# A change to a kernel

A Trainium2 kernel in raw Bass. Each change is traced through the code before it is run; then its result is given, and at the end why.

## The inputs

From the reference program:

~~~python
D_MODEL = 1024
BATCH = 1
SEQ = 512
DEPTH = 2
MLA_HEADS = 8
MLA_NOPE = 64
MLA_ROPE = 32
MLA_V = 64
MLA_Q_RANK = 256
MLA_KV_RANK = 128
ROPE_BASE = 10000.0
Q_BLOCK = 128
POS_MAX_OFFSET = 4096
MLSTM_HEADS = 4
MLSTM_DH = 64
MLSTM_CHUNK = 64
M_INIT = -1e30
SSD_HEADS = 4
SSD_HEADDIM = 64
SSD_GROUPS = 2
SSD_HPG = SSD_HEADS // SSD_GROUPS
SSD_STATE = 128
SSD_CONV = 5
SSD_CHUNK = 128
MLA_OUT = MLA_HEADS * MLA_V
MLSTM_W = MLSTM_HEADS * MLSTM_DH
SSD_INNER = SSD_HEADS * SSD_HEADDIM
MIX_WIDTH = MLA_OUT + MLSTM_W + SSD_INNER
SSD_CONV_DIM = SSD_INNER + 2 * SSD_GROUPS * SSD_STATE
IN_SIZES = (MLA_Q_RANK, MLA_KV_RANK, MLA_ROPE,
            MLSTM_W, MLSTM_W, MLSTM_W, MLSTM_W, 4 * MLSTM_HEADS,
            SSD_INNER, SSD_CONV_DIM, 2 * SSD_HEADS)
IN_WIDTH = sum(IN_SIZES)
N_GROUPS = 4
EXPERTS_PER_GROUP = 4
N_EXPERTS = N_GROUPS * EXPERTS_PER_GROUP
TOP_K = 2
D_EXPERT = 256
DEEPNORM_ALPHA = (2 * DEPTH) ** 0.25
DEEPNORM_BETA = (8 * DEPTH) ** -0.25
def setup_inputs(seed=0):
    out = dict(first_inputs(seed))
    for name, value in second_inputs(seed + 1).items():
        if name != "x":
            out[name + "_2"] = value
    return out
def setup_inputs(seed=0):
    import zlib
    import numpy as np
    out = dict(_drawn_inputs(seed))
    spreads = {}
    factors = {'mla_q_norm': 8.0,
     'mla_kv_norm': 8.0,
     'mlstm_norm': 8.0,
     'ssd_conv_b': 5.749,
     'ssd_d': 8.0,
     'ssd_norm': 6.686,
     'router_group_b': 7.279,
     'router_expert_b': 8.0,
     'norm_mix_w_2': 3.586,
     'gdn_norm_w_2': 17.921,
     'lru_conv_b_2': 8.977,
     'lru_gate_a_b_2': 198.424,
     'lru_gate_x_b_2': 53.082,
     'norm_mlp_w_2': 11.393,
     'final_norm_w_2': 22.054}
    for name, (base, spread) in spreads.items():
        noise = np.random.default_rng([zlib.crc32(name.encode()), seed]).standard_normal(out[name].shape)
        drawn = base * np.exp(spread * noise) if base else spread * noise
        out[name] = __import__('jax').numpy.asarray(drawn.astype(out[name].dtype))
    for name, factor in factors.items():
        out[name] = (out[name] * factor).astype(out[name].dtype)
    return out
~~~

## The kernel

This version passes the check below. Parts that the changes do not touch are left out, as marked.

~~~python
import math
from contextlib import ExitStack, contextmanager
import numpy as np
import concourse.bass as bass
from concourse import mybir
F32 = mybir.dt.float32
F32R = mybir.dt.float32r
I32 = mybir.dt.int32
ALU = mybir.AluOpType
ACT = mybir.ActivationFunctionType
AX = mybir.AxisListType
P = 128
S = 512
NT = S // P
D = 1024
KD = D // P
# ... lines 17 to 19 left out
HEADS, NOPE, ROPE, VD = 8, 64, 32, 64
# ... lines 21 to 24 left out
C_QN, C_KVN, C_CW, C_CB, C_DS, C_SN, C_SGN, C_SB, C_AL, C_IB, C_MN, C_N = 0, 2, 3, 33, 39, 41, 43, 44, 45, 46, 47, 49
R_RB, R_L1, R_L2, R_N = 0, 20, 20 + 2 * D, 20 + 4 * D
A_DUP, A_PERM, A_SELR, A_BD, A_N = 0, 64, 192, 704, 832
GR = 40
TERMS = ((0, 0), (0, 1), (1, 0))
class Chain:
    def __init__(self, eng, sem):
        self.eng, self.sem, self.n = eng, sem, 0
    def __call__(self, ins):
        ins.then_inc(self.sem, 1)
        self.n += 1
        self.eng.wait_ge(self.sem, self.n)
@contextmanager
def stage(nc, name, *names):
    with ExitStack() as ctx:
        sems = [ctx.enter_context(nc.semaphore(n)) for n in names]
        with nc.Block(f"{name}_{nc.next_id()}", no_gpsimd_drain=True) as block:
            yield block, sems
        nums = [s.num for s in sems]
        nc.all_engine_barrier(sems_to_clear=range(min(nums), max(nums) + 1))
def rms_parts(act, link, outs, variances, scales, eps, done):
    for out, var, scale in zip(outs, variances, scales):
        link(act.activation(out, var, ACT.Ln, scale=scale, bias=eps))
    for out in outs:
        act.activation(out, out, ACT.Exp, scale=-0.5).then_inc(done, 1)
# ... lines 50 to 53 left out
def constants(nc, m, consts_dram, pos_dram):
    with stage(nc, "constants", "pool_step", "const_in", "pos_in", "dve_step", "angle", "sine", "table", "placed") as (block, sems):
        pool_step, const_in, pos_in, dve_step, angle, sine, table, placed = sems
        @block.sync
        def _(sp):
            sp.dma_start(m.X[:, :, :], m.x_dram.rearrange("(t p) d -> p t d", p=P)).then_inc(const_in, 16)
            sp.dma_start(m.CC[:, :], consts_dram).then_inc(const_in, 16)
            sp.dma_start(m.AUX[:, :], m.d["aux"]).then_inc(const_in, 16)
# ... lines 62 to 78 left out
        def _(dve):
# ... lines 80 to 96 left out
            link(dve.tensor_scalar(m.TAB[r, :], k, m.CC[r, 3:4], None, ALU.mult))
# ... lines 98 to 100 left out
            link(dve.tensor_scalar(m.TAB[:, :], m.TAB[:, :], SCALE, None, ALU.mult))
        @block.tensor
        def _(pe):
            pe.wait_ge(const_in, 48)
            pe.wait_ge(table, 1)
            pe.matmul(m.ps[0][:, :], m.AUX[64:128, A_PERM:A_PERM + P], m.TAB[64:128, :], start=True, stop=True).then_inc(placed, 1)
        @block.scalar
        def _(act):
            act.dma_start(m.posi[:, :], pos_dram.to_broadcast([P, S])).then_inc(pos_in, 16)
            act.wait_ge(angle, 1)
            act.activation(m.kk[64:128, :], m.ang[64:128, :], ACT.Sin).then_inc(sine, 1)
def transpose_stage(nc, m, XS=None, loads=None, params=None):
    with stage(nc, "transpose_stage", "transposed", "xt_act", "xt_dve", "param_in") as (block, (transposed, xt_act, xt_dve, param_in)):
# ... lines 114 to 128 left out
        def _(act):
            chunks = range(KD) if XS else range(0, KD, 2)
            for k in chunks:
                act.wait_ge(transposed, k + 1)
                act.copy(XS[:, 0, k, :] if XS else m.XT[:, k, :], m.ps[k][:, :]).then_inc(xt_act, 1)
            act.wait_ge(xt_act, len(chunks))
        @block.vector
        def _(dve):
            if XS:
                for k in range(KD):
                    dve.wait_ge(xt_act, k + 1)
                    dve.tensor_tensor(XS[:, 1, k, :], m.ps[k][:, :], XS[:, 0, k, :].bitcast(F32), ALU.subtract).then_inc(xt_dve, 1)
                dve.wait_ge(xt_dve, KD)
            else:
                for k in range(1, KD, 2):
# ... lines 144 to 158 stand in the diff
        def _(sp):
            for i in range(4, NB):
                sp.wait_ge(w_low, i - 3)
                sp.dma_start(m.raw[:, i % 4, :], m.d["w_in"][bass.ds(layer, 1), i].rearrange("a p n -> p (a n)")).then_inc(m.raw_in[i % 4], 16)
            sp.wait_ge(w_low, NB - 2)
            sp.dma_start(m.w_mla, m.d["w_mla"][bass.ds(layer, 1)].rearrange("a p n -> p (a n)")).then_inc(m.mla_in, 16)
        @block.tensor
        def _(pe):
            for i in range(9):
                pe.wait_ge(w_low, i + 1)
                for g in (2 * i, 2 * i + 1):
                    if g >= 8:
                        pe.wait_ge(home, g - 7)
                    step = 0
                    for k in range(KD):
                        at = k * 256 + g % 2 * P
                        for hw, hx in TERMS:
                            last = pe.matmul(m.ps[g % 8][:, :], WS[:, i % 2, hw, at:at + P], XS[:, hx, k, :], start=(step == 0), stop=(step == 3 * KD - 1))
                            step += 1
                    last.then_inc(unit_done, 1)
            pe.wait_ge(home, GT - 7)
            pe.wait_ge(rows_ready, 1)
            for n, rows in enumerate((FS, SP)):
                for t in range(NT):
# ... lines 183 to 188 stand in the diff
                for t in range(NT):
                    last = pe.transpose(m.ps[(XN + c) % 8][:, t * P:(t + 1) * P], mx.XC[:, c, t * P:(t + 1) * P], m.ident[:, :])
                last.then_inc(unit_done, 1)
# ... lines 192 to 202 stand in the diff
        @block.scalar
        def _(act):
            link = Chain(act, act_step)
            for i in range(NB):
                act.wait_ge(m.raw_in[i % 4], 16 * (i // 4 + 1))
                if i >= 2:
                    act.wait_ge(unit_done, 2 * (i - 1))
                act.copy(WS[:, i % 2, 0, :], m.raw[:, i % 4, :]).then_inc(w_high, 1)
                if i == 2:
                    act.wait_ge(home, 2)
                    link(act.activation(mx.CO[R, 0:1], m.CP[R, C_AL:C_AL + 1], ACT.Exp))
                    link(act.mul(mx.CO[R, 0:1], mx.CO[R, 0:1], -1.0))
                    link(act.activation(mx.CO[R, 1:2], m.CP[R, C_SB:C_SB + 1], ACT.Identity, scale=m.CP[R, C_SGN:C_SGN + 1]))
                    link(act.activation(SC, SC, ACT.Identity, scale=m.CP[R, C_SGN:C_SGN + 1], bias=mx.CO[R, 1:2]))
                    link(act.activation(IG, IG, ACT.Identity, bias=m.CP[R, C_IB:C_IB + 1]))
                    act.sem_inc(biased, 1)
                if i == 4:
                    act.wait_ge(abs_ready, 1)
                    link(act.activation(T1, T1, ACT.Exp))
                    act.activation(T1, T1, ACT.Ln, bias=1.0).then_inc(log_ready, 1)
# ... lines 223 to 237 stand in the diff
            gate = Chain(dve, gate_step)
            def convolve(c):
                for tap in (0, 1, 3, 4, 2):
                    w = m.CP[:, C_CW + 5 * c + tap:C_CW + 5 * c + tap + 1]
# ... lines 242 to 247 left out
            def home_of(g):
                dve.wait_ge(unit_done, g + 1)
                return m.ps[g % 8]
            bank = home_of(0)
            dve.tensor_copy(mx.CQ[:, 2, :], bank[:, :]).then_inc(home, 1)
            bank = home_of(1)
            dve.tensor_copy(SC, bank[R, :])
            dve.tensor_copy(IG, bank[64:64 + GR, :])
            dve.tensor_tensor(mx.KRT[:, :], bank[:, :], m.KTAB[:, :], ALU.mult).then_inc(home, 1)
            for c in range(6):
                g = 2 + c
                bank = home_of(g)
                dve.tensor_copy(mx.XB[:, c, 2:2 + S], bank[:, :]).then_inc(home, 1)
                if c == 0:
                    dve.wait_ge(margins, 2)
                dve.wait_ge(home, g + 1)
# ... lines 264 to 267 left out
                if c == 5:
                    dve.wait_ge(log_ready, 1)
                    dve.wait_ge(cleared, 2)
# ... lines 271 to 274 left out
                    gate(dve.tensor_tensor(FS, IG, CS, ALU.subtract))
                    gate(dve.tensor_tensor_scan(mx.NM[0:8, :], m.zeros[0:8, :], FS[0:8, :], -3e38, ALU.add, ALU.max))
                    gate(dve.tensor_tensor_scan(mx.NM[32:40, ::-1], m.zeros[32:40, ::-1], FS[32:40, ::-1], -3e38, ALU.add, ALU.max))
                    dve.tensor_tensor(mx.EM[R, :], CS, mx.NM[R, :], ALU.add).then_inc(max_ready, 1)
                    gate(dve.tensor_scalar(mx.NM[R, :], mx.NM[R, :], -1.0, None, ALU.mult))
                    dve.sem_inc(rows_ready, 1)
            for n, dst in enumerate([mx.CQ[:, 0, :], mx.CQ[:, 1, :], mx.Z[:, 0, :], mx.Z[:, 1, :], mx.MQ[:, 0, :], mx.MQ[:, 1, :]]):
                bank = home_of(8 + n)
                dve.tensor_copy(dst, bank[:, :]).then_inc(home, 1)
            for c in range(2):
                bank = home_of(14 + c)
                dve.tensor_scalar(mx.MK[:, c, :], bank[:, :], 0.125, None, ALU.mult).then_inc(home, 1)
            for c in range(2):
                bank = home_of(16 + c)
# ... lines 289 to 302 stand in the diff
            pool.memset(mx.NM[R, :], 0.0).then_inc(cleared, 1)
            pool.memset(mx.XB[:, :, 0:2], 0.0).then_inc(margins, 1)
            pool.memset(mx.XB[:, :, 2 + S:4 + S], 0.0).then_inc(margins, 1)
            pool.memset(mx.VX[:, :, :, 0:64], 0.0).then_inc(margins, 1)
            for i in range(NB):
                pool.wait_ge(w_high, i + 1)
                pool.tensor_tensor(WS[:, i % 2, 1, :], m.raw[:, i % 4, :], WS[:, i % 2, 0, :].bitcast(F32), ALU.subtract).then_inc(w_low, 1)
                if i == 0:
                    pool.wait_ge(margins, 3)
                    for h in range(4):
# ... lines 313 to 337 stand in the diff
            sp.wait_ge(rows_out, 16)
            for q in range(2):
                sp.dma_start(m.raw[:, q, :], m.d["w_out"][bass.ds(layer, 1), q].rearrange("a p n -> p (a n)")).then_inc(m.out_in, 16)
        @block.tensor
# ... lines 342 to 372 stand in the diff
                if i >= 2:
                    pe.wait_ge(pt_low, i - 1)
                for k in range(NT):
                    last = pe.transpose(m.ps[4 + i % 2][:, k * P:(k + 1) * P], PR[:, i % 4, k * P:(k + 1) * P], m.ident[:, :])
                last.then_inc(probs_t, 1)
            def values_of(u, ks):
                h, half = divmod(u, 2)
                if ks[0] == 0:
                    pe.wait_ge(pt_low, 2 * u + 2)
                    if u == 0:
                        pe.wait_ge(v_low, NT)
                    if half == 0 and h >= 1:
                        pe.wait_ge(head_home, h)
                n = 0
                for k in ks:
                    for hv, hp in TERMS:
                        last = pe.matmul(O[0:64, half * 256:(half + 1) * 256], a.VS[:, hv, k, h * 64:(h + 1) * 64], a.PT[:, u % 3, hp, k, :],
# ... lines 390 to 406 stand in the diff
                    scores_of(step)
                if 3 <= step < NI + 3:
                    turned(step - 3)
                if step >= 6:
                    u, part = divmod(step - 6, 2)
                    values_of(u, (2 * part, 2 * part + 1))
                if step < NI:
                    if t == 0 and h + 1 < HEADS:
                        query(h + 1)
                    if t == 1 and h + 1 < HEADS:
                        key(h + 1)
                    if h == 0:
# ... lines 419 to 445 stand in the diff
                    i = step - 4
                    act.wait_ge(probs_t, i + 1)
                    u = i // 2
                    if u >= 3:
                        act.wait_ge(pv, 2 * (u - 2))
                    act.copy(a.PT[:, u % 3, 0, :, i % 2 * P:(i % 2 + 1) * P], m.ps[4 + i % 2][:, :].rearrange("p (k n) -> p k n", k=NT)).then_inc(pt_high, 1)
                if step >= 10 and t == 2:
                    hp = (step - 10) // NT
# ... lines 454 to 459 stand in the diff
                    act.activation(PR[:, step % 4, :], m.ps[step % 4][:, :], ACT.Exp, bias=a.NM[:, step % 4:step % 4 + 1],
                                   accum_out=a.SM[:, step % 4:step % 4 + 1]).then_inc(probs, 1)
# ... lines 462 to 500 stand in the diff
                    dve.wait_ge(scores, step + 1)
# ... lines 502 to 521 stand in the diff
                    dve.wait_ge(pt_high, i + 1)
                    if u >= 3:
# ... lines 524 to 543 stand in the diff
    NS = len(streams)
    row_of = [32 * d + h + (4 if kind == "ssd" else 0) for kind, h, d, _ in streams]
    last_of_base = {b: max(s for s, x in enumerate(streams) if x[3] == b) for b in range(6)}
    names = ("dve_step", "row_in0", "row_in1", "row_in2", "row_in3", "row_in4", "row_in5", "row_masked", "decay", "base_done", "weighted", "applied", "num_home", "den_home",
             "inv_den", "spread", "scaled", "h_sum", "mean_done", "centred", "h_squares", "var_done", "log_done", "inv_std", "gained", "y_mlstm",
             "y_gated", "y_squares", "y_sums", "y_log", "y_inv", "y_done")
    with stage(nc, "scans", *names) as (block, sems):
        (dve_step, row_in0, row_in1, row_in2, row_in3, row_in4, row_in5, row_masked, decay, base_done, weighted, applied, num_home, den_home,
         inv_den, spread, scaled, h_sum, mean_done, centred, h_squares, var_done, log_done, inv_std, gained, y_mlstm,
         y_gated, y_squares, y_sums, y_log, y_inv, y_done) = sems
# ... lines 554 to 564 left out
        def _(sp):
            for s in range(NS):
                if s >= RR:
                    sp.wait_ge(decay, 4 * (s - RR + 1))
                sp.dma_start(g.ROW[:, s % RR, :], m.gate_dram[row_of[s]:row_of[s] + 1, :].to_broadcast([P, S])).then_inc(row_in[s % RR], 16)
        @block.gpsimd
        def _(pool):
# ... lines 572 to 586 left out
            for c in range(2):
                pool.wait_ge(gained, c + 1)
                pool.tensor_tensor(m.XT[:, 4 + c, :], g.HS[:, c, :], mx.O[:, c, :], ALU.mult).then_inc(y_mlstm, 1)
            pool.wait_ge(y_mlstm, 2)
        @block.tensor
        def _(pe):
# ... lines 593 to 595 left out
            def spread_of(c):
# ... lines 597 to 600 left out
                for d, bank in enumerate((A, B)):
                    at = A_SELR + (2 * c + d) * P
                    pe.matmul(bank[:, :], m.AUX[0:GR, at:at + P], g.RD[0:GR, :], start=True, stop=True).then_inc(spread, 1)
            def mean_of():
                pe.wait_ge(scaled, 4)
                for c, bank in enumerate((A, B)):
                    pe.wait_ge(h_sum, c + 1)
                    pe.matmul(bank[:, :], m.AUX[:, A_BD:A_BD + P], g.HS[:, c, :], start=True, stop=True).then_inc(mean_done, 1)
            def var_of():
                for c, bank in enumerate((A, B)):
                    pe.wait_ge(h_squares, c + 1)
                    pe.matmul(bank[:, :], m.AUX[:, A_BD:A_BD + P], g.NB[:, c, 0, :], start=True, stop=True).then_inc(var_done, 1)
            def y_sum(c):
# ... lines 614 to 616 left out
                pe.matmul((A, B)[c][:, :], m.ones[:, :], g.YQ[:, c, :], start=True, stop=True).then_inc(y_sums, 1)
# ... lines 618 to 650 left out
        def _(act):
            def number_home(s):
                kind, h, d, b = streams[s]
                act.wait_ge(applied, 4 * s + 4)
                act.copy(g.NB[64 * (h % 2):64 * (h % 2) + 64, h // 2, d, :], m.ps[6 + d][64:128, :]).then_inc(num_home, 1)
            for s, (kind, h, d, b) in enumerate(streams):
                r = row_of[s]
                for j in range(NT):
# ... lines 659 to 665 left out
                    bias = mx.GN[:, 0, j, r:r + 1]
# ... lines 667 to 672 left out
                if s == 13:
                    act.wait_ge(var_done, 2)
                    for c, bank in enumerate((A, B)):
                        act.activation(g.RS[:, c, :], bank[:, :], ACT.Ln, bias=1e-5).then_inc(log_done, 1)
                    act.wait_ge(log_done, 2)
                    for c in range(2):
                        act.activation(g.RS[:, c, :], g.RS[:, c, :], ACT.Exp, scale=-0.5).then_inc(inv_std, 1)
                if s == 14:
                    act.wait_ge(y_sums, 1)
                    act.activation(g.YI[:, 0, :], A[:, :], ACT.Ln, scale=1.0 / P, bias=1e-6).then_inc(y_log, 1)
                    act.wait_ge(y_log, 1)
                    act.activation(g.YI[:, 0, :], g.YI[:, 0, :], ACT.Exp, scale=-0.5).then_inc(y_inv, 1)
# ... lines 685 to 770 left out
        rows_in, raw_in, w_high, w_low, xt_high, xt_low, tile_done, dve_step, var_ready, inv_ready, shift_ready, standard = sems
        at = R_L1
# ... lines 773 to 1142 left out
        rows_in, mix_in0, mix_in1, mix_in2, mix_in3, dve_step, var_ready, inv_ready, shift_ready, standard = sems
        mix_in = (mix_in0, mix_in1, mix_in2, mix_in3)
        at = R_L2
# ... lines 1146 to 1187 left out
def rms_transpose(nc, m, n, XS, gain, extra=None):
# ... lines 1189 to 1228 left out
def in_projection_2(nc, m, b, q):
    names = ("unit_done", "home_act", "home_dve", "w_high", "w_low", "conv_step", "conv_done", "margins",
             "silu_done", "raw0", "raw1", "raw2", "raw3")
    with stage(nc, "in_projection_2", *names) as (block, (unit_done, home_act, home_dve, w_high, w_low, conv_step, conv_done, margins, silu_done, *raw)):
        homes = [q.QB[:, c, 3:3 + S] for c in range(12)] + [b.Z[:, c, :] for c in range(4)]
        homes += [b.LX[:, c, 3:3 + S] for c in range(4)] + [b.LG[:, c, :] for c in range(4)]
        NU = len(homes) + 1
# ... lines 1236 to 1245 left out
        def _(pe):
            for u in range(NU):
# ... lines 1248 to 1252 left out
                width, n = (GR, GR) if u == NU - 1 else (256, P)
# ... lines 1254 to 1316 left out
def gdn_prepare(nc, m, b, q):
    names = ("act_step", "dve_step", "squares", "sums", "logs", "inv", "biased", "abs_ready", "log_ready",
             "rows_a", "rows_b", "rows_c", "rows_t", "conv_step")
    with stage(nc, "gdn_prepare", *names) as (block, sems):
        act_step, dve_step, squares, sums, logs, inv, biased, abs_ready, log_ready, rows_a, rows_b, rows_c, rows_t, conv_step = sems
# ... lines 1322 to 1400 left out
        dve_step, nat_done, nat_home, row_done, row_used, decay, tri_done, tri_home, ready, conv_step, gates_done, soft_step = sems
# ... lines 1402 to 1613 left out
        w_done, w_home, v_done, v_home, o_done, o_home, s_done, s_home, dve_step = sems
# ... lines 1615 to 1670 left out
def gdn_norm(nc, m, b, w):
    with stage(nc, "gdn_norm", "act_step", "dve_step", "squares", "sums", "inv") as (block, sems):
        act_step, dve_step, squares, sums, inv = sems
# ... lines 1674 to 1749 left out
def feed_forward(nc, m, f):
    names = ("raw0", "raw1", "raw2", "raw3", "w_high", "w_low", "block_done", "unit_done", "tile_done", "relu_done", "squared", "u_high", "u_low", "summed")
    QB = 8
    with stage(nc, "feed_forward", *names) as (block, sems):
        raw, (w_high, w_low, block_done, unit_done, tile_done, relu_done, squared, u_high, u_low, summed) = sems[:4], sems[4:]
# ... lines 1755 to 1783 left out
        def _(pe):
            with pe.Fori(0, 2) as two:
                for a in range(2):
                    parts = two * 2 + a
                    mine, other = 4 * a, 4 - 4 * a
                    for q in range(4):
                        pe.wait_ge(w_low, parts * QB + q + 5)
                        for c in range(2):
# ... lines 1792 to 1802 left out
                            last.then_inc(unit_done, 1)
                    for q in range(4, QB):
# ... lines 1805 to 1812 left out
                        for t in range(NT):
                            bank = m.ps[(mine if half else other) + t]
# ... lines 1815 to 1825 left out
        def _(dve):
            dve.sem_inc(summed, 8)
            with dve.Fori(0, 2) as two:
                for a in range(2):
                    parts = two * 2 + a
                    mine, other = 4 * a, 4 - 4 * a
                    for u in range(8):
                        bank = m.ps[mine + u % 4][:, :]
                        dve.wait_ge(unit_done, parts * 8 + u + 1)
                        dve.tensor_scalar(f.SQ[:, u % 2, :], bank, 0.0, None, ALU.max).then_inc(relu_done, 1)
                        dve.wait_ge(relu_done, parts * 8 + u + 1)
                        dve.tensor_tensor(f.SQ[:, u % 2, :], f.SQ[:, u % 2, :], f.SQ[:, u % 2, :], ALU.mult).then_inc(squared, 1)
                        dve.wait_ge(squared, parts * 8 + u + 1)
                        dve.tensor_copy(f.US[:, 0, u, :], f.SQ[:, u % 2, :]).then_inc(u_high, 1)
                        dve.wait_ge(u_high, parts * 8 + u + 1)
                        dve.tensor_tensor(f.US[:, 1, u, :], f.SQ[:, u % 2, :], f.US[:, 0, u, :].bitcast(F32), ALU.subtract).then_inc(u_low, 1)
# ... lines 1842 to 1847 left out
def final_norm(nc, m, n, out):
    names = ("row_in", "act_step", "inv", "dve_step", "finished", "out_done")
    with stage(nc, "final_norm", *names) as (block, (row_in, act_step, inv, dve_step, finished, out_done)):
        @block.sync
        def _(sp):
            sp.dma_start(n.FN[:, :], m.d["final_norm"].to_broadcast([P, D])).then_inc(row_in, 16)
# ... lines 1854 to 1858 left out
        def _(act):
            for t in range(NT):
                act.activation(n.XN[:, t, :], m.X[:, t, :], ACT.Square, accum_out=n.SS[:, t:t + 1]).then_inc(act_step, 1)
            act.wait_ge(act_step, NT)
            act.activation(n.SS[:, :], n.SS[:, :], ACT.Sqrt, scale=1.0 / D, bias=1e-6).then_inc(inv, 1)
# ... lines 1864 to 1872 left out
class Bag:
    pass
def sb(nc, ctx, name, *shape):
    return ctx.enter_context(nc.sbuf_tensor(f"{name}_{nc.next_id()}", list(shape), F32))
def sbr(nc, ctx, name, *shape):
    return ctx.enter_context(nc.sbuf_tensor(f"{name}_{nc.next_id()}", list(shape), F32R))
def build(nc, d, out):
    with ExitStack() as ctx:
        m = Bag()
        m.X = sb(nc, ctx, "X", P, NT, D)
        m.XT = sb(nc, ctx, "XT", P, KD, S)
        m.ident = sb(nc, ctx, "ident", P, P)
        m.ones = sb(nc, ctx, "ones", P, P)
# ... lines 1886 to 1889 left out
        m.TAB = sb(nc, ctx, "TAB", P, S)
        m.KTAB = sb(nc, ctx, "KTAB", P, S)
        m.AUX = sb(nc, ctx, "AUX", P, A_N)
        m.CC = sb(nc, ctx, "CC", P, 8)
        m.CP = sb(nc, ctx, "CP", P, K_N)
# ... lines 1895 to 1901 left out
        m.ps = [ctx.enter_context(nc.psum_tensor(f"bank{i}", [P, S], F32)) for i in range(8)]
        m.raw_in = [ctx.enter_context(nc.semaphore(f"raw_in{i}")) for i in range(4)]
        m.mla_in = ctx.enter_context(nc.semaphore("mla_in"))
        m.out_in = ctx.enter_context(nc.semaphore("out_in"))
        with ExitStack() as c1:
# ... lines 1907 to 1913 left out
            m.w_mla = m.raw[:, 2:4, :].rearrange("p a n -> p (a n)")[:, 0:3072]
            with nc.Fori(0, DEPTH) as layer:
                one = bass.ds(layer, 1)
# ... lines 1917 to 1919 left out
                def layer_params(sp, sem):
                    sp.dma_start(m.CP[:, 0:C_N], d["cols"][one].rearrange("a p n -> p (a n)")).then_inc(sem, 16)
                    sp.dma_start(m.RP[:, :], d["rows"][one, R_RB:R_RB + 20].to_broadcast([P, 20])).then_inc(sem, 16)
                    sp.dma_start(m.WR[:, :, :].rearrange("p k n -> p (k n)"), d["w_router"][one].rearrange("a p n -> p (a n)")).then_inc(sem, 16)
                    return 3
                with ExitStack() as c2:
                    mx = Bag()
                    mx.VX = sb(nc, c2, "VX", P, NT, 4, P)
                    mx.O = sb(nc, c2, "O", P, 2, S)
# ... lines 1929 to 1935 left out
                    mx.CO = sb(nc, c2, "CO", P, 2)
                    mx.GN = sb(nc, c2, "GN", P, 2, NT, GR)
                    mx.XN = sb(nc, c2, "XN", P, NT, 256)
                    with ExitStack() as c3:
# ... lines 1940 to 1954 stand in the diff
                        a.SM = sb(nc, c3, "SM", P, 4)
                        a.RC = sb(nc, c3, "RC", P, 4)
                        mla(nc, m, layer, mx, a)
                    with ExitStack() as c3:
                        g = Bag()
# ... lines 1960 to 1965 left out
                        g.RS = sb(nc, c3, "RS", P, 2, S)
# ... lines 1967 to 1971 left out
                with ExitStack() as c2:
                    ln = Bag()
# ... lines 1974 to 1978 left out
                    with ExitStack() as c3:
                        XS = sbr(nc, c3, "XS", P, 2, KD, S)
                        WS = sbr(nc, c3, "WS", P, 4, 2, KD * 256)
                        norm_stage(nc, m, ln, layer, XS, WS)
                    transpose_stage(nc, m)
                    with ExitStack() as c3:
                        r = Bag()
# ... lines 1986 to 1999 left out
                        r.VAL = sbr(nc, c3, "VAL", P, NT, NE, 2)
                        r.HOT = sbr(nc, c3, "HOT", P, 2, NT, P)
# ... lines 2002 to 2024 left out
        with ExitStack() as c1:
# ... lines 2026 to 2039 left out
            with ExitStack() as c2:
# ... lines 2041 to 2043 left out
                def params(sp, sem):
                    sp.dma_start(m.CP[:, 0:K_N], d["cols_2"]).then_inc(sem, 16)
# ... lines 2046 to 2049 left out
                    n.XN = sb(nc, c3, "XN", P, NT, D)
# ... lines 2051 to 2059 left out
                q.SQ = sb(nc, c2, "SQ", P, 2, S)
                q.RS = sb(nc, c2, "RS", P, 8, S)
# ... lines 2062 to 2079 left out
                w.S = sb(nc, c2, "S", P, GH, P)
# ... lines 2081 to 2104 left out
                n.XN = sb(nc, c2, "XN", P, NT, D)
# ... lines 2106 to 2110 left out
                f.SQ = sb(nc, c2, "SQ", P, 2, S)
# ... lines 2112 to 2114 left out
                n.XN = sb(nc, c2, "XN", P, NT, D)
# ... lines 2116 to 2121 left out
def layer_arrays(i):
# ... lines 2123 to 2141 left out
    w_mla = np.concatenate([tiles(uq), ukv[..., :NOPE].reshape(L, P, 512), ukv[..., NOPE:].reshape(L, P, 512)], -1)
# ... lines 2143 to 2189 left out
        at = slice(64 * half, 64 * half + 64)
# ... lines 2191 to 2233 left out
~~~

## The check

Each version is built for the chip and then run in the instruction-level simulator with its race detector on. The run must end, and the outputs must be finite and agree with the reference within bounds. A version can fail by a data race, a semaphore race, a deadlock, NaN or inf, wrong values, a read of memory that it has not written, or a refusal by the build. The simulator fills memory that was never written with NaN and refuses most reads of bytes that still belong to an earlier tile.

## Change 1, to the kernel above

~~~diff
--- before.py
+++ after.py
@@ -144,15 +144,18 @@
                     dve.wait_ge(transposed, k + 1)
                     dve.tensor_copy(m.XT[:, k, :], m.ps[k][:, :]).then_inc(xt_dve, 1)
                 dve.wait_ge(xt_dve, KD // 2)
-def in_projection(nc, m, layer, mx, XS, WS):
+def in_projection(nc, m, layer, mx, a, XS, WS):
     names = ("unit_done", "home", "w_high", "w_low", "conv_step", "margins", "conv_done", "silu_done", "act_step", "biased", "abs_ready", "log_ready",
-             "gate_step", "max_ready", "rows_ready", "cleared")
+             "gate_step", "max_ready", "rows_ready", "cleared", "squares", "mean_log", "inv_rms", "kr_high", "k_high", "q_high", "q_low")
     with stage(nc, "in_projection", *names) as (block, sems):
         (unit_done, home, w_high, w_low, conv_step, margins, conv_done, silu_done, act_step, biased, abs_ready, log_ready,
-         gate_step, max_ready, rows_ready, cleared) = sems
+         gate_step, max_ready, rows_ready, cleared, squares, mean_log, inv_rms, kr_high, k_high, q_high, q_low) = sems
         NB = 10
         COLS = 18
-        GT, XN, V = COLS, COLS + 1, COLS + 3
+        GT, KV2, Q2, KR, XN, V, K0, Q0 = COLS, COLS + 1, COLS + 2, COLS + 3, COLS + 4, (COLS + 6, COLS + 7, COLS + 10, COLS + 11), COLS + 8, COLS + 9
+        SQ = (m.XT[:, 6, :], mx.XN[:, 0:2, :].rearrange("p t n -> p (t n)"), mx.XN[:, 2:4, :].rearrange("p t n -> p (t n)"))
+        RS = (m.XT[:, 4, :], m.XT[:, 3, :])
+        Q0T = m.XT[:, 5, :]
         R = slice(0, GR)
         T1, SP, CS, FS, SC, IG = (m.XT[R, n, :] for n in range(6))
         @block.sync
@@ -183,6 +186,14 @@
                     at = (n * NT + t) * GR
                     last = pe.transpose(m.ps[GT % 8][:, at:at + GR], rows[:, t * P:(t + 1) * P], m.ident[R, R])
             last.then_inc(unit_done, 1)
+            pe.wait_ge(home, KV2 - 7)
+            pe.wait_ge(squares, 3)
+            pe.matmul(m.ps[KV2 % 8][:, :], m.ones[:, :], SQ[0], start=True, stop=True).then_inc(unit_done, 1)
+            pe.wait_ge(home, Q2 - 7)
+            pe.matmul(m.ps[Q2 % 8][:, :], m.ones[:, :], SQ[1], start=True, stop=False)
+            pe.matmul(m.ps[Q2 % 8][:, :], m.ones[:, :], SQ[2], start=False, stop=True).then_inc(unit_done, 1)
+            pe.wait_ge(home, KR - 7)
+            pe.matmul(m.ps[KR % 8][64:128, :], m.AUX[:, A_DUP:A_DUP + 64], mx.KRT[:, :], start=True, stop=True).then_inc(unit_done, 1)
             for c in range(2):
                 pe.wait_ge(home, XN + c - 7)
                 pe.wait_ge(silu_done, c + 1)
@@ -192,11 +203,21 @@
             i = NB - 1
             pe.wait_ge(w_low, NB)
             for t in range(NT):
-                pe.wait_ge(home, V + t - 7)
+                if t == 2:
+                    pe.wait_ge(m.mla_in, 16)
+                    pe.wait_ge(home, K0 - 7)
+                    pe.wait_ge(home, KV2 + 1)
+                    pe.matmul(m.ps[K0 % 8][0:64, :], m.w_mla[:, 2048:2112], mx.CQ[:, 2, :], start=True, stop=True).then_inc(unit_done, 1)
+                    pe.wait_ge(home, Q0 - 7)
+                    pe.wait_ge(home, Q2 + 1)
+                    for k in range(2):
+                        last = pe.matmul(m.ps[Q0 % 8][:, :], m.w_mla[:, k * 1024:k * 1024 + P], mx.CQ[:, k, :], start=(k == 0), stop=(k == 1))
+                    last.then_inc(unit_done, 1)
+                pe.wait_ge(home, V[t] - 7)
                 step = 0
                 for k in range(KD):
                     for hw, hx in TERMS:
-                        last = pe.matmul(m.ps[(V + t) % 8][:, 0:256], XS[:, hx, k, t * P:(t + 1) * P], WS[:, i % 2, hw, k * 256:(k + 1) * 256],
+                        last = pe.matmul(m.ps[V[t] % 8][:, 0:256], XS[:, hx, k, t * P:(t + 1) * P], WS[:, i % 2, hw, k * 256:(k + 1) * 256],
                                          start=(step == 0), stop=(step == 3 * KD - 1))
                         step += 1
                 last.then_inc(unit_done, 1)
@@ -223,15 +244,32 @@
                 if i == 6:
                     act.wait_ge(max_ready, 1)
                     act.activation(mx.EM[R, :], mx.EM[R, :], ACT.Exp, scale=-1.0)
+                if i == 7:
+                    act.wait_ge(home, 10)
+                    for c, width in ((2, 128), (0, 256), (1, 256)):
+                        act.activation(SQ[(c + 1) % 3], mx.CQ[:, c, :], ACT.Square, scale=width ** -0.5).then_inc(squares, 1)
             for c in range(6):
                 act.wait_ge(conv_done, c + 1)
                 act.activation(mx.XC[:, c, :], mx.XC[:, c, :], ACT.Silu, bias=m.CP[:, C_CB + c:C_CB + c + 1]).then_inc(silu_done, 1)
             act.wait_ge(home, COLS)
             for c in range(2):
                 act.activation(mx.Z[:, c, :], mx.Z[:, c, :], ACT.Silu).then_inc(silu_done, 1)
+            for c, g in enumerate((KV2, Q2)):
+                act.wait_ge(unit_done, g + 1)
+                act.activation(RS[c], m.ps[g % 8][:, :], ACT.Ln, bias=1e-6).then_inc(mean_log, 1)
+            for c in range(2):
+                act.wait_ge(mean_log, c + 1)
+                act.activation(RS[c], RS[c], ACT.Exp, scale=-0.5).then_inc(inv_rms, 1)
+            act.wait_ge(unit_done, KR + 1)
+            act.copy(a.KS[0][64:128, 0, :], m.ps[KR % 8][64:128, :]).then_inc(kr_high, 1)
             for c in range(2):
                 act.activation(mx.O[:, c, :], mx.O[:, c, :], ACT.Sigmoid).then_inc(silu_done, 1)
             act.wait_ge(silu_done, 10)
+            act.wait_ge(unit_done, K0 + 1)
+            act.copy(a.KS[0][0:64, 0, :], m.ps[K0 % 8][0:64, :]).then_inc(k_high, 1)
+            act.wait_ge(home, Q0 + 1)
+            act.copy(a.QS[0][:, 0, :], Q0T).then_inc(q_high, 1)
+            act.wait_ge(q_high, 1)
         @block.vector
         def _(dve):
             link = Chain(dve, conv_step)
@@ -289,14 +327,29 @@
                 dve.tensor_copy(mx.O[:, c, :], bank[:, :]).then_inc(home, 1)
             bank = home_of(GT)
             dve.tensor_copy(mx.GN[:, :, :, :].rearrange("p a t r -> p (a t r)"), bank[:, 0:2 * NT * GR]).then_inc(home, 1)
+            dve.wait_ge(inv_rms, 1)
+            dve.scalar_tensor_tensor(out=mx.CQ[:, 2, :], in0=mx.CQ[:, 2, :], scalar=m.CP[:, C_KVN:C_KVN + 1], in1=RS[0], op0=ALU.mult, op1=ALU.mult).then_inc(home, 1)
+            dve.wait_ge(inv_rms, 2)
+            for c in range(2):
+                last = dve.scalar_tensor_tensor(out=mx.CQ[:, c, :], in0=mx.CQ[:, c, :], scalar=m.CP[:, C_QN + c:C_QN + c + 1],
+                                                in1=RS[1], op0=ALU.mult, op1=ALU.mult)
+            last.then_inc(home, 1)
+            dve.wait_ge(kr_high, 1)
+            dve.tensor_tensor(a.KS[0][64:128, 1, :], m.ps[KR % 8][64:128, :],
+                              a.KS[0][64:128, 0, :].bitcast(F32), ALU.subtract).then_inc(home, 1)
             for c in range(2):
                 bank = home_of(XN + c)
                 dve.tensor_copy(mx.XN[:, :, c * P:(c + 1) * P], bank[:, :].rearrange("p (t n) -> p t n", t=NT)).then_inc(home, 1)
             dve.wait_ge(margins, 4)
             for t in range(NT):
-                bank = home_of(V + t)
+                if t == 2:
+                    dve.wait_ge(k_high, 1)
+                    dve.tensor_tensor(a.KS[0][0:64, 1, :], m.ps[K0 % 8][0:64, :], a.KS[0][0:64, 0, :].bitcast(F32), ALU.subtract).then_inc(home, 1)
+                    bank = home_of(Q0)
+                    dve.tensor_tensor(Q0T, bank[:, :], m.TAB[:, :], ALU.mult).then_inc(home, 1)
+                bank = home_of(V[t])
                 dve.tensor_copy(mx.VX[:, t, :, 64:128], bank[:, 0:256].rearrange("p (h d) -> p h d", h=4)).then_inc(home, 1)
-            dve.wait_ge(home, V + NT)
+            dve.wait_ge(home, V[3] + 1)
         @block.gpsimd
         def _(pool):
             pool.memset(CS, 0.0).then_inc(cleared, 1)
@@ -313,25 +366,24 @@
                         for d in range(2):
                             last = pool.memset(mx.VX[:, :, h, 32 * d + h:32 * d + h + 1], 1.0)
                     last.then_inc(margins, 1)
+            pool.wait_ge(q_high, 1)
+            pool.tensor_tensor(a.QS[0][:, 1, :], Q0T, a.QS[0][:, 0, :].bitcast(F32), ALU.subtract).then_inc(q_low, 1)
+            pool.wait_ge(q_low, 1)
 def mla(nc, m, layer, mx, a):
     NI = HEADS * NT
-    names = ("act_step", "dve_step", "squares", "sums", "inv_rms", "normed", "kr_done", "kr_high", "kr_low", "q_done", "q_home", "q_high", "q_low",
+    names = ("turn_copied", "q_done", "q_home", "q_high", "q_low",
              "k_done", "k_high", "k_low", "v_done", "v_high", "v_low", "scores", "neg_max", "probs", "inv_sum", "probs_normed",
              "probs_t", "pt_high", "pt_low", "pv", "head_home", "rows_out")
     with stage(nc, "mla", *names) as (block, sems):
-        (act_step, dve_step, squares, sums, inv_rms, normed, kr_done, kr_high, kr_low, q_done, q_home, q_high, q_low,
+        (turn_copied, q_done, q_home, q_high, q_low,
          k_done, k_high, k_low, v_done, v_high, v_low, scores, neg_max, probs, inv_sum, probs_normed,
          probs_t, pt_high, pt_low, pv, head_home, rows_out) = sems
         w = m.w_mla
         wq = w[:, 0:2048].rearrange("p (k n) -> p k n", k=2)
         wk = w[:, 2048:2560]
         wv = w[:, 2560:3072]
-        SQ = m.XT[:, 0:3, :]
-        RS = (m.XT[:, 4, :], m.XT[:, 3, :])
         PR = m.XT[:, 4:8, :]
         O, Q = m.ps[6], m.ps[7]
-        def key_bank(h):
-            return m.ps[7 if h else 5]
         @block.sync
         def _(sp):
             sp.dma_start(m.gate_dram, mx.NM[0:GR, :]).then_inc(rows_out, 16)
@@ -342,31 +394,27 @@
         def _(pe):
             def query(h):
                 if h >= 2:
-                    pe.wait_ge(k_low, h)
-                if h == 1:
-                    pe.wait_ge(q_home, 1)
+                    pe.wait_ge(k_low, h - 1)
                 for k in range(2):
                     last = pe.matmul(Q[:, :], wq[:, k, h * P:(h + 1) * P], mx.CQ[:, k, :], start=(k == 0), stop=(k == 1))
                 last.then_inc(q_done, 1)
             def key(h):
-                if h >= 1:
-                    pe.wait_ge(q_home, h + 1)
-                pe.matmul(key_bank(h)[0:64, :], wk[:, h * 64:(h + 1) * 64], mx.CQ[:, 2, :], start=True, stop=True).then_inc(k_done, 1)
+                pe.wait_ge(q_home, h)
+                pe.matmul(Q[0:64, :], wk[:, h * 64:(h + 1) * 64], mx.CQ[:, 2, :], start=True, stop=True).then_inc(k_done, 1)
             def value(t):
                 if t >= 1:
                     pe.wait_ge(v_low, t)
                 pe.matmul(O[:, :], mx.CQ[:, 2, t * P:(t + 1) * P], wv, start=True, stop=True).then_inc(v_done, 1)
             def scores_of(i):
                 h, t = divmod(i, NT)
-                if t == 0:
-                    pe.wait_ge(k_low, h + 1)
-                    pe.wait_ge(q_low, h + 1)
-                if i == 0:
-                    pe.wait_ge(kr_low, 1)
+                if t == 0 and h:
+                    pe.wait_ge(k_low, h)
+                    pe.wait_ge(q_low, h)
+                    pe.wait_ge(turn_copied, 1)
                 if i >= 4:
                     pe.wait_ge(probs, i - 3)
                 for n, (hk, hq) in enumerate(TERMS):
-                    last = pe.matmul(m.ps[i % 4][:, :], a.QS[:, h % 2, hq, t * P:(t + 1) * P], a.KS[:, h % 2, hk, :], start=(n == 0), stop=(n == 2))
+                    last = pe.matmul(m.ps[i % 4][:, :], a.QS[h % 2][:, hq, t * P:(t + 1) * P], a.KS[h % 2][:, hk, :], start=(n == 0), stop=(n == 2))
                 last.then_inc(scores, 1)
             def turned(i):
                 pe.wait_ge(probs_normed, i + 1)
@@ -390,17 +438,6 @@
                                          start=(k == 0 and n == 0), stop=(k == NT - 1 and n == 3 * len(ks) - 1))
                         n += 1
                 last.then_inc(pv, 1)
-            pe.wait_ge(squares, 1)
-            pe.matmul(m.ps[1][:, :], m.ones[:, :], SQ[:, 0, :], start=True, stop=True).then_inc(sums, 1)
-            pe.matmul(m.ps[2][64:128, :], m.AUX[:, A_DUP:A_DUP + 64], mx.KRT[:, :], start=True, stop=True).then_inc(kr_done, 1)
-            pe.wait_ge(squares, 2)
-            pe.matmul(m.ps[0][:, :], m.ones[:, :], SQ[:, 1, :], start=True, stop=False)
-            pe.matmul(m.ps[0][:, :], m.ones[:, :], SQ[:, 2, :], start=False, stop=True).then_inc(sums, 1)
-            pe.wait_ge(m.mla_in, 16)
-            pe.wait_ge(normed, 1)
-            key(0)
-            pe.wait_ge(normed, 2)
-            query(0)
             for step in range(NI + 6):
                 h, t = divmod(step, NT)
                 if step < NI:
@@ -419,27 +456,16 @@
                         value(t)
         @block.scalar
         def _(act):
-            link = Chain(act, act_step)
-            def inverse(c, bank, width):
-                act.wait_ge(sums, c + 1)
-                link(act.activation(RS[c], bank[:, :], ACT.Ln, scale=1.0 / width, bias=1e-6))
-                act.activation(RS[c], RS[c], ACT.Exp, scale=-0.5).then_inc(inv_rms, 1)
             def query_high(h):
-                act.wait_ge(q_home, h + 1)
+                act.wait_ge(q_home, h)
                 if h >= 2:
                     act.wait_ge(scores, NT * (h - 1))
-                act.copy(a.QS[:, h % 2, 0, :], a.QT[:, :]).then_inc(q_high, 1)
+                act.copy(a.QS[h % 2][:, 0, :], a.QT[:, :]).then_inc(q_high, 1)
             def key_high(h):
-                act.wait_ge(k_done, h + 1)
+                act.wait_ge(k_done, h)
                 if h >= 2:
                     act.wait_ge(scores, NT * (h - 1))
-                act.copy(a.KS[0:64, h % 2, 0, :], key_bank(h)[0:64, :]).then_inc(k_high, 1)
-            inverse(0, m.ps[1], 128)
-            act.wait_ge(kr_done, 1)
-            act.copy(a.KS[64:128, :, 0, :], m.ps[2][64:128, :].rearrange("p (a n) -> p a n", a=1).to_broadcast([64, 2, S])).then_inc(kr_high, 1)
-            inverse(1, m.ps[0], 256)
-            key_high(0)
-            query_high(0)
+                act.copy(a.KS[h % 2][0:64, 0, :], Q[0:64, :]).then_inc(k_high, 1)
             for step in range(NI + 7):
                 h, t = divmod(step, NT)
                 if 4 <= step < NI + 4:
@@ -454,6 +480,11 @@
                     act.wait_ge(pv, 4 * (hp + 1))
                     act.copy(m.XT[64 * (hp % 2):64 * (hp % 2) + 64, hp // 2, :], O[0:64, :]).then_inc(head_home, 1)
                 if step < NI:
+                    if h + 1 < HEADS:
+                        if t == 1:
+                            query_high(h + 1)
+                        if t == 2:
+                            key_high(h + 1)
                     act.wait_ge(neg_max, step + 1)
                     if step >= 4:
                         act.wait_ge(probs_t, step - 3)
@@ -462,39 +493,19 @@
                     if h == 0:
                         act.wait_ge(v_done, t + 1)
                         act.copy(a.VS[:, 0, t, :], O[:, :]).then_inc(v_high, 1)
-                    if h + 1 < HEADS:
-                        if t == 1:
-                            query_high(h + 1)
-                        if t == 2:
-                            key_high(h + 1)
             act.wait_ge(head_home, HEADS)
         @block.vector
         def _(dve):
-            link = Chain(dve, dve_step)
             def query_home(h):
-                dve.wait_ge(q_done, h + 1)
-                if h >= 1:
-                    dve.wait_ge(q_low, h)
+                dve.wait_ge(q_done, h)
+                if h >= 2:
+                    dve.wait_ge(q_low, h - 1)
                 dve.tensor_tensor(a.QT[:, :], Q[:, :], m.TAB[:, :], ALU.mult).then_inc(q_home, 1)
             def key_low(h):
-                dve.wait_ge(k_high, h + 1)
+                dve.wait_ge(k_high, h)
                 if h >= 2:
                     dve.wait_ge(scores, NT * (h - 1))
-                dve.tensor_tensor(a.KS[0:64, h % 2, 1, :], key_bank(h)[0:64, :], a.KS[0:64, h % 2, 0, :].bitcast(F32), ALU.subtract).then_inc(k_low, 1)
-            dve.tensor_tensor(SQ[:, 0, :], mx.CQ[:, 2, :], mx.CQ[:, 2, :], ALU.mult).then_inc(squares, 1)
-            dve.tensor_tensor(SQ[:, 1:3, :], mx.CQ[:, 0:2, :], mx.CQ[:, 0:2, :], ALU.mult).then_inc(squares, 1)
-            dve.wait_ge(inv_rms, 1)
-            dve.scalar_tensor_tensor(out=mx.CQ[:, 2, :], in0=mx.CQ[:, 2, :], scalar=m.CP[:, C_KVN:C_KVN + 1], in1=RS[0], op0=ALU.mult, op1=ALU.mult).then_inc(normed, 1)
-            dve.wait_ge(kr_high, 1)
-            dve.tensor_tensor(a.KS[64:128, :, 1, :], m.ps[2][64:128, :].rearrange("p (a n) -> p a n", a=1).to_broadcast([64, 2, S]),
-                              a.KS[64:128, :, 0, :].bitcast(F32), ALU.subtract).then_inc(kr_low, 1)
-            dve.wait_ge(inv_rms, 2)
-            for c in range(2):
-                last = dve.scalar_tensor_tensor(out=mx.CQ[:, c, :], in0=mx.CQ[:, c, :], scalar=m.CP[:, C_QN + c:C_QN + c + 1],
-                                                in1=RS[1], op0=ALU.mult, op1=ALU.mult)
-            last.then_inc(normed, 1)
-            key_low(0)
-            query_home(0)
+                dve.tensor_tensor(a.KS[h % 2][0:64, 1, :], Q[0:64, :], a.KS[h % 2][0:64, 0, :].bitcast(F32), ALU.subtract).then_inc(k_low, 1)
             for step in range(NI + 4):
                 h, t = divmod(step, NT)
                 if step < NI:
@@ -502,20 +513,12 @@
                     if step >= 4:
                         dve.wait_ge(probs, step - 3)
                     dve.reduce_max(a.NM[:, step % 4:step % 4 + 1], m.ps[step % 4][:, :], AX.X, negate=True).then_inc(neg_max, 1)
-                    if h + 1 < HEADS and t == 1:
-                        query_home(h + 1)
                 if 1 <= step <= NI:
                     i = step - 1
                     dve.wait_ge(probs, i + 1)
                     if i >= 4:
                         dve.wait_ge(probs_normed, i - 3)
                     dve.reciprocal(a.RC[:, i % 4:i % 4 + 1], a.SM[:, i % 4:i % 4 + 1]).then_inc(inv_sum, 1)
-                if step < NI:
-                    if h == 0:
-                        dve.wait_ge(v_high, t + 1)
-                        dve.tensor_tensor(a.VS[:, 1, t, :], O[:, :], a.VS[:, 0, t, :].bitcast(F32), ALU.subtract).then_inc(v_low, 1)
-                    if h + 1 < HEADS and t == 2:
-                        key_low(h + 1)
                 if step >= 4:
                     i = step - 4
                     u = i // 2
@@ -524,20 +527,30 @@
                         dve.wait_ge(pv, 2 * (u - 2))
                     dve.tensor_tensor(a.PT[:, u % 3, 1, :, i % 2 * P:(i % 2 + 1) * P], m.ps[4 + i % 2][:, :].rearrange("p (k n) -> p k n", k=NT),
                                       a.PT[:, u % 3, 0, :, i % 2 * P:(i % 2 + 1) * P].bitcast(F32), ALU.subtract).then_inc(pt_low, 1)
+                if step < NI:
+                    if h + 1 < HEADS:
+                        if t == 0:
+                            query_home(h + 1)
+                        if t == 2:
+                            key_low(h + 1)
+                    if h == 0:
+                        dve.wait_ge(v_high, t + 1)
+                        dve.tensor_tensor(a.VS[:, 1, t, :], O[:, :], a.VS[:, 0, t, :].bitcast(F32), ALU.subtract).then_inc(v_low, 1)
         @block.gpsimd
         def _(pool):
             def query_low(h):
-                pool.wait_ge(q_high, h + 1)
+                pool.wait_ge(q_high, h)
                 if h >= 2:
                     pool.wait_ge(scores, NT * (h - 1))
-                pool.tensor_tensor(a.QS[:, h % 2, 1, :], a.QT[:, :], a.QS[:, h % 2, 0, :].bitcast(F32), ALU.subtract).then_inc(q_low, 1)
-            query_low(0)
+                pool.tensor_tensor(a.QS[h % 2][:, 1, :], a.QT[:, :], a.QS[h % 2][:, 0, :].bitcast(F32), ALU.subtract).then_inc(q_low, 1)
+            pool.tensor_copy(a.KS[1][64:128, :, :], a.KS[0][64:128, :, :]).then_inc(turn_copied, 1)
+            pool.wait_ge(turn_copied, 1)
             for i in range(NI):
                 h, t = divmod(i, NT)
+                if t == 1 and h + 1 < HEADS:
+                    query_low(h + 1)
                 pool.wait_ge(inv_sum, i + 1)
                 pool.tensor_scalar(PR[:, i % 4, :], PR[:, i % 4, :], a.RC[:, i % 4:i % 4 + 1], None, ALU.mult).then_inc(probs_normed, 1)
-                if t == 1 and h + 1 < HEADS:
-                    query_low(h + 1)
 def scans(nc, m, mx, g):
     streams = [("mlstm", h, d, h) for h in range(4) for d in range(2)]
     streams += [("ssd", h, d, 4 + h // 2) for h in range(4) for d in range(2)]
@@ -1940,15 +1953,17 @@
                         mx.CQ = sb(nc, c3, "CQ", P, 3, S)
                         mx.KRT = sb(nc, c3, "KRT", P, S)
                         mx.TP = m.XT[:, 7, :]
+                        a = Bag()
+                        a.QS = [sbr(nc, c3, "QS", P, 2, S)]
+                        a.KS = [sbr(nc, c3, "KS", P, 2, S)]
                         with ExitStack() as c4:
                             XS = sbr(nc, c4, "XS", P, 2, KD, S)
                             WS = sbr(nc, c4, "WS", P, 2, 2, KD * 256)
                             transpose_stage(nc, m, XS, first_loads, layer_params)
-                            in_projection(nc, m, layer, mx, XS, WS)
-                        a = Bag()
+                            in_projection(nc, m, layer, mx, a, XS, WS)
                         a.QT = sb(nc, c3, "QT", P, S)
-                        a.QS = sbr(nc, c3, "QS", P, 2, 2, S)
-                        a.KS = sbr(nc, c3, "KS", P, 2, 2, S)
+                        a.QS.append(sbr(nc, c3, "QS", P, 2, S))
+                        a.KS.append(sbr(nc, c3, "KS", P, 2, S))
                         a.VS = sbr(nc, c3, "VS", P, 2, NT, S)
                         a.PT = sbr(nc, c3, "PT", P, 3, 2, NT, 256)
                         a.NM = sb(nc, c3, "NM", P, 4)
~~~

### Trace

1. The hunks in order.
- `in_projection` takes `a` and seven more semaphores. Groups become GT=18, KV2=19, Q2=20, KR=21, XN=22,23, V=(24,25,28,29), K0=26, Q0=27. SQ lies over XT[6] and the two halves of `mx.XN`; RS over XT[4], XT[3]; Q0T over XT[5].
- PE gains the sums, the rotary-key matmul, K0 and Q0.
- ACT gains the squares at i == 7, Ln/Exp, and the KR, K0 and Q0 copies.
- DVE gains the normalisations and KS low parts; Pool gains the QS low part.
- `mla` loses its prologue. Its q and k counts shift by one, every key goes to bank 7, and `turn_copied` is added. Several calls move within a step.
- Allocation: QS[0] and KS[0] come before XS and WS, the other pair after.

2. Do the `unit_done` and `home` counts agree? PE issues 18, 19, 20, 21, 22, 23, 24, 25, then K0 and Q0 at t == 2, then 28, 29, with one increment each: 19 to 30. DVE increments `home` at GT (19), CQ[2] (20), CQ[0:2] (21), KR (22), XN (23, 24), V0, V1 (25, 26), K0 (27), Q0 (28), V2, V3 (29, 30). `dve.wait_ge(home, V[3] + 1)` is 30. Equal.

3. Is each bank free when PE writes it? KV2 uses bank 3 after home 12 (group 11). Q2 uses bank 4 after 13, KR bank 5 after 14, XN banks 6 and 7 after 15 and 16. V0 and V1 use banks 0 and 1 after 17 and 18. K0 uses bank 2 after 19 and 20, Q0 bank 3 after 20 and 21. V2 uses bank 4 after 21, V3 bank 5 after 22. Banks 3 and 4 are read by ACT's Ln, not by DVE, but homes 20 and 21 come after `inv_rms`, which follows Ln through `mean_log`. Bank 5 is read by ACT and then DVE through `kr_high`; bank 2 likewise through `k_high`. By the Trainium skill's PSUM page, two engines reading one bank and quadrant together also collide; these pairs are serial.

4. Do the squares read finished CQ? `act.wait_ge(home, 10)` covers groups 0, 8 and 9, i.e. CQ[2], CQ[0], CQ[1]. The index (c+1)%3 gives 0, 1, 2, with widths 128, 256, 256. Square with scale width^-0.5 gives x²/width, so the ones matmul gives the mean and Ln needs only the bias. The values match the old formula. PE waits for `squares` 3.

5. Do the overlays clobber anything live?
- XT[6] lies outside the six row buffers and TP at XT[7]; the inner convolve lines are left out, so another use there cannot be seen.
- XN is overwritten by DVE only after unit_done 23, past the Q2 matmuls that read it.
- RS[1] covers FS, which PE transposes in group 18; ACT writes it after unit_done 21.
- RS[0] covers SC, whose users precede `rows_ready`, on which PE waited.
- Q0T covers IG, last read by the chained FS subtraction on DVE itself.

6. Is CQ overwritten while still being squared? The path is squares → PE → unit_done → Ln → Exp → `inv_rms` → DVE. It also covers DVE's read of its own earlier CQ writes, since ACT waited for home 10. PE waits for home 20 before K0 and 21 before Q0.

7. Can the stage deadlock? ACT at i == 7 needs home 10, which needs groups through 9 and `log_ready` from i == 4. Ln needs unit_done 20, hence home 12, `rows_ready` and squares 3, all earlier. DVE's `kr_high` needs unit_done 22, hence home 14. K0 needs home 20 and `mla_in`; that DMA is issued at w_low 8. ACT's `home, Q0 + 1` needs `k_high`, which ACT gave just before. No cycle.

8. Are weights and operands right? Columns 2048:2112 are head 0's key weights; k*1024 to +128 is head 0 of each query half. The DMA fills raw slots 2 and 3, last used by i = 6 and 7, both done at w_low 8. DVE's paired PSUM and SBUF inputs start on the same partition, and Pool touches SBUF only. `mla` drops its `mla_in` wait, but PE, the only reader, has already waited. Where `mla_in` is cleared is left out.

9. Are head 0's tiles complete at the barrier? DVE waits home 30, ACT q_high, Pool q_low. KS[0] high and low lie behind home 27, and QS[0] behind q_low. `scores_of(0)` without waits is covered.

10. Bank 7 in `mla`: query(1) writes at step 0. DVE reads it (q_home 1); key(1) waits for that. ACT, then DVE read the key; query(2) waits k_low 1. At head 7, query(7) waits k_low 6, and key(7) waits q_home 7. Counts are equal to h because head 0 is gone. QT is rewritten by query_home(h) after q_low h-1, which follows ACT's copy. QS[h%2] and KS[h%2] are rewritten after scores 4(h-1), the end of head h-2.

11. KS[1] partitions 64:128: written only by Pool's copy of both parts, and PE waits `turn_copied` before head 1. ACT and DVE write only 0:64. Nothing later rewrites the upper half.

12. Deadlock in the moved calls? Step 0: DVE query_home(1) needs q_done 1, which PE gives before value(0); v_low 1 follows. Step 1: PE key(1) needs q_home 1; ACT query_high(1) needs the same. Step 2: ACT key_high(1) needs k_done 1 from PE step 1; DVE key_low(1) follows. Step 4: PE needs k_low 1, q_low 1 (Pool i = 1, before its inv_sum wait) and turn_copied; all come earlier. Middle, step 16: DVE's pt_low for i = 12 needs pt_high from ACT step 16, which needs PE's transpose at step 15; then query_home(5) needs q_done 5, whose k_low 4 came at DVE step 14. Step 18: ACT waits pv 12 from PE step 17, then k_done 5 from step 17. Last, step 28 on: no h + 1, only the unchanged drain. No cycle.

13. Space: XS and WS take 65,536 bytes, and the first QS and KS now add 8,192 beside them. The visible or inferable tiles come to about 205,600 bytes if XC is a view of XB, and 12,288 more if it is separate, against about 212,800. The deciding lines are left out. The tap order (0, 1, 3, 4, 2), centre last, would suit an in-place convolution, but that stays an inference; the total cannot be formed.

14. Weighing: counts, banks, overlays and both stages' waits close. The riskiest new access is RS and SQ over live XT and XN bytes, closed by `act.wait_ge(unit_done, g + 1)` and by `home_of(XN + c)`. The remaining doubt is the build's space, H, followed by unseen uses of XT[6]. The forecast is a pass.

Verdict before the run: it passes the check (chance of passing: 82 in 100).

### Result

The version passed the check. It also gave the right result on a Trainium2 chip.

## Why change 1 passed

A near version failed with a data race:

~~~text
RaceCondition: Serialization hazard (Pool instruction with Q7 core 0 reading SBUF partitions 64-79 then Pool instruction with Q7 core 4 reading SBUF partitions 64-79): the earlier instruction is Pool instruction #40 and engine Pool is only synchronized with Pool instructions through #39 when the current instruction issues; two Q7 cores both reading, or both writing, the same 16 SBUF partitions at the same time can corrupt data and hang the Pool engine (seen on trn2 hardware). Make the Pool engine wait for the earlier instruction's completion before it issues the current one.
Earlier instruction:
[cut]
~~~

From that version to this one:

~~~diff
--- before.py
+++ after.py
@@ -545,4 +545,5 @@
                 pool.tensor_tensor(a.QS[h % 2][:, 1, :], a.QT[:, :], a.QS[h % 2][:, 0, :].bitcast(F32), ALU.subtract).then_inc(q_low, 1)
             pool.tensor_copy(a.KS[1][64:128, :, :], a.KS[0][64:128, :, :]).then_inc(turn_copied, 1)
+            pool.wait_ge(turn_copied, 1)
             for i in range(NI):
                 h, t = divmod(i, NT)
~~~

The easiest place to break is Pool's new copy, `pool.tensor_copy(a.KS[1][64:128, :, :], a.KS[0][64:128, :, :])`. Q7 cores are counted from the operand's start partition, so core 0 serves partitions 64-79 in this copy. In the next Pool instruction, `pool.tensor_scalar(PR[:, i % 4, :], ...)` for i = 0, the operand starts at 0 and core 4 serves partitions 64-79.

The GPSIMD page says that consecutive Pool instructions are no barrier between cores, and that completion gates only what waits on the semaphore. Its stated case is a stale read; the rule that two cores may not both read the same 16 partitions comes from the message.

`pool.wait_ge(turn_copied, 1)` makes Pool wait for the copy. Without it, `pool.wait_ge(inv_sum, i + 1)` does not help. For i = 0 that count follows scores, `neg_max`, `probs` and the reciprocal, and PE waits for `turn_copied` only under `if t == 0 and h:`.

The near version differs by this one line. Its message names Pool #40, core 0 against core 4, partitions 64-79, with Pool synchronized only through #39. The listings of both instructions are cut, but the cores fit the copy and the `tensor_scalar` that follows it, and a wait on the copy's own semaphore removes the fault.

The trace in hindsight. The pass rests on the counts and bank orders of steps 2, 3, 10 and 12, which recount correctly: `home` ends at 30, and `key_low(4)` falls in DVE step 14.

The gap is in step 11. It follows `turn_copied` only to PE and never mentions Pool's own `pool.wait_ge(turn_copied, 1)` or the shift of cores at start partition 64. Step 14 then names RS and SQ as the riskiest access, although the near run shows that the copy was a real one.

Step 5 (XT[6] beside the unseen convolve lines), step 8 (the clearing of `mla_in`) and step 13 (a space total built on a guess about XC) rested on left-out lines. The result settles that the build fits, and no fault from the first two was reported.

To carry over. When a change adds a Pool instruction that starts at a partition other than 0, work out which Q7 core serves each 16 partitions in it and in the next Pool instruction.
